# A change to a kernel

A Trainium2 kernel in raw Bass. Each change is traced through the code before it is run; then its result is given, and at the end why.

## The inputs

From the reference program:

~~~python
D_MODEL = 1024
BATCH = 1
SEQ = 256
DEPTH = 2
RET_HEADS = 4
RET_DK = 64
RET_DV = 64
RET_CHUNK = 128
ROPE_BASE = 10000.0
RWKV_HEADS = 6
RWKV_HEAD = 64
RWKV_W = RWKV_HEADS * RWKV_HEAD
DECAY_LORA = 64
AAA_LORA = 64
GATE_LORA = 128
RWKV_GN_EPS = 64e-5
GLA_HEADS = 4
GLA_DK = 48
GLA_DV = 96
GLA_GATE_LORA = 16
GLA_GATE_NORMALIZER = 16.0
GLA_CHUNK = 64
D_MIX = RET_HEADS * RET_DV + RWKV_W + GLA_HEADS * GLA_DV
PEER_HEADS = 8
PEER_NKEYS = 128
PEER_NEXPERTS = PEER_NKEYS * PEER_NKEYS
PEER_QDIM = 256
PEER_QHALF = PEER_QDIM // 2
PEER_TOPK = 16
PEER_BLOCK = 128
NORM_EPS = 1e-6
HEAD_NORM_EPS = 1e-5
RET_SIZES = (RET_HEADS * RET_DK, RET_HEADS * RET_DK, RET_HEADS * RET_DV, RET_HEADS * RET_DV)
RWKV_SIZES = (RWKV_W, RWKV_W, RWKV_W, DECAY_LORA, AAA_LORA, GATE_LORA)
GLA_SIZES = (GLA_HEADS * GLA_DK, GLA_HEADS * GLA_DK, GLA_HEADS * GLA_DV, GLA_GATE_LORA, GLA_HEADS * GLA_DV)
GROUP_SIZES = (sum(RET_SIZES), sum(RWKV_SIZES), sum(GLA_SIZES))
def setup_inputs(seed: int = 0) -> dict:
    key = jax.random.key(seed)
    ks = iter(jax.random.split(key, 32))
    nrm = lambda shape, scale: jax.random.normal(next(ks), shape, jnp.float32) * scale
    L = DEPTH
    return {
        "x": nrm((BATCH, SEQ, D_MODEL), 1.0),
        "norm_mix": 1.0 + nrm((L, D_MODEL), 0.02),
        "norm_ffn": 1.0 + nrm((L, D_MODEL), 0.02),
        "norm_final": 1.0 + nrm((D_MODEL,), 0.02),
        "w_in": nrm((L, D_MODEL, D_IN), D_MODEL ** -0.5),
        "w_out": nrm((L, D_MIX, D_MODEL), D_MIX ** -0.5),
        "rwkv_mu": jax.random.uniform(next(ks), (L, sum(RWKV_SIZES)), jnp.float32),
        "rwkv_w_up": nrm((L, DECAY_LORA, RWKV_W), 0.5 * DECAY_LORA ** -0.5),
        "rwkv_w_bias": jax.random.uniform(next(ks), (L, RWKV_W), jnp.float32, -6.0, 1.0),
        "rwkv_a_up": nrm((L, AAA_LORA, RWKV_W), AAA_LORA ** -0.5),
        "rwkv_a_bias": nrm((L, RWKV_W), 0.5),
        "rwkv_g_up": nrm((L, GATE_LORA, RWKV_W), GATE_LORA ** -0.5),
        "rwkv_k_k": 0.85 + nrm((L, RWKV_W), 0.1),
        "rwkv_k_a": 1.0 + nrm((L, RWKV_W), 0.1),
        "rwkv_r_k": nrm((L, RWKV_HEADS, RWKV_HEAD), 0.1),
        "rwkv_ln_w": 1.0 + nrm((L, RWKV_W), 0.02),
        "rwkv_ln_b": nrm((L, RWKV_W), 0.02),
        "gla_gk_up": nrm((L, GLA_GATE_LORA, GLA_HEADS * GLA_DK), GLA_GATE_LORA ** -0.5),
        "gla_gk_bias": nrm((L, GLA_HEADS * GLA_DK), 0.5),
        "gla_norm_w": 1.0 + nrm((L, GLA_HEADS * GLA_DV), 0.02),
        "peer_w_q": nrm((L, D_MODEL, PEER_HEADS * PEER_QDIM), D_MODEL ** -0.5),
        "peer_sub_keys": nrm((L, PEER_HEADS, 2, PEER_NKEYS, PEER_QHALF), PEER_QHALF ** -0.5),
        "peer_u": nrm((L, PEER_NEXPERTS, D_MODEL), D_MODEL ** -0.5),
        "peer_v": nrm((L, PEER_NEXPERTS, D_MODEL), PEER_TOPK ** -0.5),
    }
def setup_inputs(seed=0):
    import zlib
    import numpy as np
    out = dict(_drawn_inputs(seed))
    spreads = {}
    factors = {'norm_final': 9.046,
     'rwkv_ln_w': 2.903,
     'rwkv_ln_b': 3.049,
     'gla_norm_w': 2.971,
     'norm_ffn': 3.118}
    for name, (base, spread) in spreads.items():
        noise = np.random.default_rng([zlib.crc32(name.encode()), seed]).standard_normal(out[name].shape)
        drawn = base * np.exp(spread * noise) if base else spread * noise
        out[name] = __import__('jax').numpy.asarray(drawn.astype(out[name].dtype))
    for name, factor in factors.items():
        out[name] = (out[name] * factor).astype(out[name].dtype)
    return out
~~~

## The kernel

This version passes the check below. Parts that the changes do not touch are left out, as marked.

~~~python
from contextlib import ExitStack
import numpy as np
import concourse.bass as bass
from concourse import mybir
F32 = mybir.dt.float32
F32R = mybir.dt.float32r
U32 = mybir.dt.uint32
F16 = mybir.dt.float16
I32 = mybir.dt.int32
ALU = mybir.AluOpType
ACT = mybir.ActivationFunctionType
AX = mybir.AxisListType
P = 128
S = 256
NT = S // P
D = 1024
DC = D // P
L = 2
# ... lines 19 to 30 left out
N_BODY, EXP_BODY, FREE, QB = 32, 7, 9, 10
N_QUAD = S // 4
ONES = 5
LATE = 4 * QB
SCRATCH = 75
# ... lines 36 to 41 stand in the diff
LOG_DECAY_SCALE = -float(np.exp(-0.5))
NORM_EPS, HEAD_EPS, GN_EPS = 1e-6, 1e-5, 64e-5
CAND_ROWS = [TOPK // (i + 1) for i in range(TOPK)]
NC = sum(CAND_ROWS)
# ... lines 46 to 62 left out
def trunk(nc, x_in, w_in, w_out, cols, small, rows, norm_final, w_q, keys, u_t, v_t, const, xconst, out):
    with ExitStack() as ctx:
        def sb(name, shape, dt=F32):
            return ctx.enter_context(nc.sbuf_tensor(name, shape, dt))
        layer_sems = []
        def sem(name, per_layer=True):
            s = ctx.enter_context(nc.semaphore(name))
            if per_layer:
                layer_sems.append(s)
# ... lines 72 to 84 stand in the diff
        IDXQ = sb("idx_quads", [P, S // 4, 8], F16)
        GATET = sb("gate_t", [P, S])
        GATEL = sb("gate_t_lo", [P, S])
        IOTAH = sb("iota_half", [P, P], F16)[:, :]
        HOTX = sb("hot_extra", [P, 1024])
        STAT = sb("stat", [P, 96])
        BIGW = 128 * S
        BIG = sb("big", [P, BIGW])
        PS = ctx.enter_context(nc.psum_tensor("ps", [P, 8, 512], F32))
# ... lines 94 to 126 left out
        Y = SIGA.rearrange("p c k n -> p (c k n)")[:, 0:768].rearrange("p (u n) -> p u n", u=12)
# ... lines 128 to 215 left out
        w_hi, w_lo, w_done = sem("w_hi"), sem("w_lo"), sem("w_done")
        q_out, sc_done, sc_out = sem("q_out"), sem("sc_done"), sem("sc_out")
        passed, arrived = sem("passed"), sem("layer_arrived")
        dve_step, act_step, pool_step = sem("dve_step"), sem("act_step"), sem("pool_step")
# ... lines 220 to 225 stand in the diff
        vring = [sem("v0_landed"), sem("v1_landed")]
        v_hi, v_lo, a_hi, a_lo, v_done = sem("v_hi"), sem("v_lo"), sem("a_hi"), sem("a_lo"), sem("v_done")
        v_top, peer_out = sem("v_top"), sem("peer_out")
        final_row, y_ready, y_scaled, stored = (sem(n, False) for n in ("final_row", "y_ready", "y_scaled", "stored"))
        ring_landed = [ring0_landed, ring1_landed]
        def lows_made(i, m):
            return w_lo, 4 * i + m + 1
        def freed(n):
            if n in SPLIT:
                return lows_made(SPLIT.index(n), 3)
            return ring_free, n - N_IN + 1
        def group_done(n):
            return w_done, 4 * SPLIT.index(n) + 4
        def u_lows_made(m, j, few):
# ... lines 240 to 247 stand in the diff
        def _(sp):
            def first_loads(l):
                sp.dma_start(COLS[:, :], cols[l]).then_inc(first_landed, 16)
                sp.dma_start(RING[:, 0, :], w_in[l, 0]).then_inc(first_landed, 16)
            def second_load(l):
                sp.dma_start(RING[:, 1, :], w_in[l, 1]).then_inc(second_landed, 16)
            for t in range(NT):
                sp.dma_start(X[:, t, :], x_in[0, t * P:(t + 1) * P, :]).then_inc(x_landed[t], 16)
            sp.dma_start(KONST[:, :], const).then_inc(const_landed, 16)
            first_loads(0)
            second_load(0)
            sp.sem_inc(go, 1)
            for l in range(L):
                sp.dma_start(XC, xconst).then_inc(params_landed, 16)
                sp.dma_start(SM, small[l]).then_inc(params_landed, 16)
                sp.dma_start(ROWS, rows[l].partition_broadcast(P)).then_inc(params_landed, 16)
                src = ([w_in[l, g] for g in range(N_IN)] + [w_out[l, g] for g in range(N_OUT)]
                       + [w_q[l, g] for g in range(PH)])
                for n in range(2, N_RING):
                    if n == Q_LOAD:
                        sp.wait_ge(ot_done, 2 * NT)
                        sp.dma_start(KEYS, keys[l]).then_inc(keys_landed, 16)
                    sp.wait_ge(*freed(n - 2))
                    sp.dma_start(RING[:, n % 2, :], src[n]).then_inc(ring_landed[n % 2], 16)
                for n in (N_RING - 2, N_RING - 1):
                    i = n % 2
                    sp.wait_ge(*freed(n))
                    sp.dma_start(RING[:, i, :], u_t[l, i]).then_inc(uring[i], 16)
                def next_u(j, few):
                    for i in range(2):
                        sp.wait_ge(*u_lows_made(4 * i + 2, j - 1, few))
                        sp.wait_ge(*u_lows_made(4 * i + 3, j - 1, few))
                        sp.dma_start(RING[:, i, :], u_t[l, 2 * j + i]).then_inc(uring[i], 16)
                for i in range(2):
                    sp.wait_ge(u_lo_pool, 4 * i + 4)
# ... lines 283 to 296 stand in the diff
                        sp.wait_ge(v_lo, 8 * j + 4 * i - 4)
                        sp.dma_start(RING[:, i, :], v_t[l, 2 * j + i]).then_inc(vring[i], 16)
                if l == L - 1:
                    sp.wait_ge(a_lo, 4)
                    sp.dma_start(FROW, norm_final.partition_broadcast(P)).then_inc(final_row, 16)
                else:
                    sp.wait_ge(v_lo, 252)
                    first_loads(l + 1)
                    sp.wait_ge(v_lo, 256)
                    second_load(l + 1)
                    sp.wait_ge(arrived, 4)
                    for s in layer_sems:
                        if s not in early:
                            sp.sem_clear(s)
                    sp.sem_inc(go, 1)
            for t in range(NT):
                sp.wait_ge(y_ready, 2 * t + 2)
                sp.wait_ge(y_scaled, t + 1)
                sp.dma_start(out[0, t * P:(t + 1) * P, :], YOUT[:, t, :]).then_inc(stored, 16)
            sp.wait_ge(stored, 16 * NT)
        @block.tensor
        def _(pe):
            pe.wait_ge(const_landed, 16)
            def turn_h(k):
                for t in range(NT):
                    pe.wait_ge(diag_ready, NT * k + t + 1)
                    for c in range(DC):
                        mm = pe.matmul(PS[:, 4 - 4 * k + c // 2, c % 2 * S + t * P:c % 2 * S + (t + 1) * P], X[:, t, c * P:(c + 1) * P], DIAG[:, t, :],
# ... lines 325 to 327 left out
            def split_products(i, bank, k=None):
                for m in range(4):
                    pe.wait_ge(*lows_made(i, m))
                    w_hi_m = EH[:, m, :].rearrange("p (c n) -> p c n", c=4)
                    w_lo_m = EL[:, m, :].rearrange("p (c n) -> p c n", c=4)
                    o = PS[:, bank, m // 2 * 256:(m // 2 + 1) * 256]
                    for c in range(4):
                        d = 4 * (m % 2) + c
                        if k is not None and m < 2:
                            pe.wait_ge(h_lo, DC * k + d + 1)
                        pe.matmul(o, w_hi_m[:, c, :], HTH[:, d, :], start=d == 0, stop=False)
                        pe.matmul(o, w_hi_m[:, c, :], HTL[:, d, :], start=False, stop=False)
                        mm = pe.matmul(o, w_lo_m[:, c, :], HTH[:, d, :], start=False, stop=d == DC - 1)
                    mm.then_inc(w_done, 1)
            def split_rows(i, bank, half):
                for t in range(NT) if half is None else [half]:
                    o = PS[:, bank, t * 256:(t + 1) * 256]
                    for m in range(4):
                        pe.wait_ge(*lows_made(i, m))
                        w_hi_m = EH[:, m, :].rearrange("p (c n) -> p c n", c=2)
                        w_lo_m = EL[:, m, :].rearrange("p (c n) -> p c n", c=2)
                        for c in range(2):
                            d = 2 * m + c
                            h_hi, h_lo = HTH[:, d, t * P:(t + 1) * P], HTL[:, d, t * P:(t + 1) * P]
                            pe.matmul(o, h_hi, w_hi_m[:, c, :], start=d == 0, stop=False)
                            pe.matmul(o, h_hi, w_lo_m[:, c, :], start=False, stop=False)
                            mm = pe.matmul(o, h_lo, w_hi_m[:, c, :], start=False, stop=d == DC - 1)
# ... lines 355 to 454 left out
            def invert():
                for n, b in enumerate(LEVELS[1:6]):
# ... lines 457 to 464 left out
                    for k in range(NT):
# ... lines 466 to 471 left out
                        for h in range(NH):
                            u = k * NH + h
                            for r in tiles:
                                first = Y[r, u, :].rearrange("p (q a b) -> p q a b", a=2, b=b)[:, :, 0, :]
                                pe.matmul(PS[r, 1 + 2 * k, h * 32:(h + 1) * 32], TB[r, u, :], first, start=True, stop=True)
# ... lines 477 to 495 left out
            def chunks():
# ... lines 497 to 504 left out
                def x_part(k):
                    for h in range(NH):
                        c, r = halves(h)
                        mm = pe.matmul(PS[:, 4 * (h % 2), c * 64:(c + 1) * 64], MASKED[:, k * NH + h, 2, :], VTOK[:, k, h * 64:(h + 1) * 64],
                                       start=k == 0 or c == 0, stop=k == 0, skip_group_check=k == 1)
# ... lines 510 to 538 left out
                for h in range(NH):
                    c, r = halves(h)
                    mm = pe.matmul(PS[:, 4 * (h % 2), c * 64:(c + 1) * 64], AR[r, c, 1, 0, :], STATE[r, c, :], start=False, stop=True, skip_group_check=True)
                mm.then_inc(chunk_x, 1)
                pe.wait_ge(chunk_o_out, 1)
                for h in range(NH):
                    c, r = halves(h)
                    pe.matmul(o_bank(h), AR[r, c, 1, 1, :], STATE[r, c, :], start=c == 0, stop=False, skip_group_check=True)
                for h in range(NH):
                    pe.matmul(o_bank(h), MASKED[:, NH + h, 3, :], VTOK[:, 1, h * 64:(h + 1) * 64], start=False, stop=False, skip_group_check=True)
# ... lines 549 to 551 left out
                for h in range(NH):
                    mm = pe.matmul(o_bank(h), MASKED[:, NH + h, 1, :], XU[:, 1, h * 64:(h + 1) * 64], start=False, stop=True, skip_group_check=True)
# ... lines 554 to 614 left out
            def turn_out(first, last):
                for t in range(NT):
                    for i, c in enumerate(OUT_CHUNKS[first:last]):
                        mm = pe.transpose(PS[:, 2 * t + i // 4, (i % 4) * P:(i % 4 + 1) * P], HN[:, t, c * P:(c + 1) * P], ident)
                    mm.then_inc(ot_done, 1)
            def out_product(i, t, f):
                n = N_IN + i // 2
                pe.wait_ge(ring_landed[n % 2], 16 * (n // 2))
                w = RING[:, n % 2, :].rearrange("p (c n) -> p c n", c=2)
                return pe.matmul(PS[:, 4 + 2 * t + f, :], OT[:, i, t * P:(t + 1) * P], w[:, i % 2, f * 512:(f + 1) * 512],
                                 start=i == 0, stop=i == DC - 1, skip_group_check=True)
# ... lines 626 to 628 left out
            def project_out():
# ... lines 630 to 638 left out
                turn_out(N_EARLY, DC)
# ... lines 640 to 672 left out
            def u_half(m, j, few):
                e, f = m // 2, m % 2
                first = j is None
                if first:
                    pe.wait_ge(u_lo_pool, m + 1)
                else:
                    pe.wait_ge(*u_lows_made(m, j, few))
                if f == 0:
                    if first and e < 2:
                        pe.wait_ge(q_out, PH)
                    elif first:
                        pe.wait_ge(u_act, e - 1)
                    else:
                        pe.wait_ge(u_act, 4 * j + e - 1)
                w_hi = EH[:, m % 4, :].rearrange("p (c n) -> p c n", c=4)
                w_lo = EL[:, m % 4, :].rearrange("p (c n) -> p c n", c=4)
                o = PS[:, 4 + e % 2, 0:S]
                for c in range(4):
                    d = 4 * f + c
                    pe.matmul(o, w_hi[:, c, :], HTH[:, d, :], start=d == 0, stop=False)
# ... lines 693 to 698 stand in the diff
                for t in range(4):
# ... lines 700 to 708 stand in the diff
            def v_half(m, j, first):
                e, f = m // 2, m % 2
                pe.wait_ge(v_lo, 8 * j + m + 1)
                pe.wait_ge(a_lo, 4 * j + e + 1)
                for t in range(NT):
                    o = PS[:, 2 * t + f, :]
                    a_hi_t, a_lo_t = AH[:, e % 2, t * P:(t + 1) * P], AL[:, e % 2, t * P:(t + 1) * P]
                    start = first and e == 0
                    pe.matmul(o, a_hi_t, EH[:, m % 4, :], start=start, stop=False, skip_group_check=True)
                    pe.matmul(o, a_hi_t, EL[:, m % 4, :], start=False, stop=False, skip_group_check=True)
                    mm = pe.matmul(o, a_lo_t, EH[:, m % 4, :], start=False, stop=True, skip_group_check=True)
                mm.then_inc(v_done, 1)
            def v_ending():
                for t in range(NT):
                    for m in range(4, 8):
                        e, f = m // 2, m % 2
                        pe.wait_ge(v_lo, 248 + m + 1)
                        pe.wait_ge(a_lo, 4 * (N_BODY - 1) + e + 1)
                        o = PS[:, 2 * t + f, :]
                        a_hi_t, a_lo_t = AH[:, e % 2, t * P:(t + 1) * P], AL[:, e % 2, t * P:(t + 1) * P]
                        pe.matmul(o, a_hi_t, EH[:, m % 4, :], start=False, stop=False, skip_group_check=True)
                        pe.matmul(o, a_hi_t, EL[:, m % 4, :], start=False, stop=False, skip_group_check=True)
                        mm = pe.matmul(o, a_lo_t, EH[:, m % 4, :], start=False, stop=True, skip_group_check=True)
# ... lines 732 to 735 left out
            for l in range(L):
# ... lines 737 to 794 left out
                for m in range(8):
                    u_half(m, None, True)
                pe.sem_inc(passed, 1)
                with pe.Fori(1, FREE) as j:
                    for m in range(8):
                        u_half(m, j, True)
                for m in range(4):
                    u_half(m, FREE, False)
# ... lines 803 to 809 stand in the diff
                    v_half(m, 0, True)
                with pe.Fori(1, N_BODY - 1) as j:
                    for m in range(8):
                        v_half(m, j, False)
                for m in range(4):
                    v_half(m, N_BODY - 1, False)
# ... lines 816 to 820 left out
        def _(act):
# ... lines 822 to 826 left out
            def squares(k, t, f):
                a = 8 * k + 2 * t + f
                act.activation(SQUARES[k][:, t, f * 512:(f + 1) * 512], X[:, t, f * 512:(f + 1) * 512], ACT.Square, accum_out=STAT[:, a:a + 1]).then_inc(sumsq_ready, 1)
# ... lines 830 to 835 left out
            def h_split(col, k):
                for c in range(DC):
                    if c % 2 == 0:
                        act.wait_ge(h_turned, 4 * k + c // 2 + 1)
                    act.activation(HTH[:, c, :], PS[:, 4 - 4 * k + c // 2, c % 2 * S:(c % 2 + 1) * S], ACT.Identity, scale=COLS[:, col + c:col + c + 1]).then_inc(h_hi, 1)
# ... lines 841 to 846 left out
            def w_high(i, m):
                act.wait_ge(w_done, 4 * i - 3 + m)
                act.copy(EH[:, m, :], RING[:, SPLIT[i] % 2, m * 512:(m + 1) * 512]).then_inc(w_hi, 1)
# ... lines 850 to 853 left out
            def first_split(m):
                act.copy(EH[:, m, :], RING[:, 0, m * 512:(m + 1) * 512]).then_inc(w_hi, 1)
# ... lines 856 to 875 left out
            def u_split(m, j, first):
                if m % 4 == 0:
                    act.wait_ge(uring[m // 4], 16 * (j + 1))
                if first and m < 4:
                    act.wait_ge(w_done, 4 * len(SPLIT) - 3 + m)
                else:
                    act.wait_ge(u_done, 8 * j + m - 3)
                act.copy(EH[:, m % 4, :], RING[:, m // 4, (m % 4) * 512:(m % 4 + 1) * 512]).then_inc(u_hi, 1)
            def u_gelu(e, j):
# ... lines 885 to 893 stand in the diff
            def u_body(j):
                for e in range(4):
                    u_pair(e, j)
# ... lines 897 to 899 left out
            def gate_rows(i, q, first, last):
                if first == 0:
                    act.wait_ge(hot_eq, q + 1)
                for n in range(first, last):
                    gate = (GATET, GATEL)[n // 4][:, bass.ds(4 * q + n % 4, 1)]
                    ins = act.activation(HOT[i][:, 8 + n, :], HOT[i][:, 4 + n % 4, :], ACT.Identity, scale=gate)
                if last == 8:
                    ins.then_inc(hot_gate, 1)
            def u_and_gates(j, quads, last):
                q = 3 * (j - QB)
                def split(m):
                    if m < 8 or not last:
                        u_split(m % 8, j + m // 8, False)
                    else:
                        v_split(m - 8, 0, True)
# ... lines 915 to 942 stand in the diff
                if first and m < 4:
                    act.wait_ge(u_done, 253 + m)
                else:
                    act.wait_ge(v_done, 8 * j + m - 3)
                act.copy(EH[:, m % 4, :], RING[:, m // 4, (m % 4) * 512:(m % 4 + 1) * 512]).then_inc(v_hi, 1)
            def a_split(e, j, first):
                if first and e < 2:
                    if e == 0:
                        act.wait_ge(quad_out, 3 + N_QUAD)
                else:
                    if first and e == 2:
# ... lines 954 to 964 left out
            for l in range(L):
# ... lines 966 to 1092 left out
                for t in range(NT):
                    act.wait_ge(ot_done, NT + t + 1)
                    act.copy(OT[:, N_EARLY:DC, t * P:(t + 1) * P], PS[:, 2 * t, 0:384].rearrange("p (c n) -> p c n", c=3)).then_inc(ot_out, 1)
# ... lines 1096 to 1111 left out
                for t in range(NT):
                    if t == NT - 1:
                        for m in range(4):
                            u_split(m, 0, True)
# ... lines 1116 to 1120 left out
                with act.Fori(1, EXP_BODY) as j:
# ... lines 1122 to 1128 left out
                for e in range(4):
                    u_pair(e, FREE - 1)
                    u_gelu(e, FREE - 1)
                    if e < 3:
                        ones(slice(SCRATCH + 8 * e, SCRATCH + 8 * e + 8), 8)
                u_pair(0, FREE)
                u_gelu(0, FREE)
                u_pair(1, FREE)
                u_gelu(1, FREE)
                u_split(0, FREE + 1, False)
                pair = IDXQ[:, :, :].rearrange("p q (m t) -> p m q t", m=2)
                for i in range(3):
# ... lines 1141 to 1143 left out
                        act.copy(pair[:, 1 - i], src.rearrange("p (q t) -> p q t", t=4)).then_inc(sel_out, 1)
                    else:
                        act.copy(IOTAH, iota).then_inc(sel_out, 1)
                        link(act.activation(GATEH, src, ACT.Identity, scale=GATE_SCALE))
# ... lines 1148 to 1154 stand in the diff
                    gate_rows(i, i, 0, 8)
                with act.Fori(QB, N_BODY - 2) as j:
                    u_and_gates(j, 3, False)
                u_and_gates(N_BODY - 2, 2, False)
                u_and_gates(N_BODY - 1, 0, True)
# ... lines 1160 to 1164 left out
                with act.Fori(1, 32) as j:
# ... lines 1166 to 1188 left out
        def _(dve):
# ... lines 1190 to 1197 left out
            def inverse_norm(k, t):
# ... lines 1199 to 1201 left out
                dve.tensor_scalar(STAT[:, m:m + 1], STAT[:, a:a + 1], STAT[:, a + 1:a + 2], NORM_EPS * D, ALU.add, ALU.add).then_inc(rms_ready, 1)
# ... lines 1203 to 1209 left out
            def h_lows(col, k):
                for c in range(DC):
                    dve.wait_ge(h_hi, DC * k + 2 * (c // 2) + 2)
                    dve.scalar_tensor_tensor(HTL[:, c, :], PS[:, 4 - 4 * k + c // 2, c % 2 * S:(c % 2 + 1) * S], COLS[:, col + c:col + c + 1],
                                             HTH[:, c, :].bitcast(F32), ALU.mult, ALU.subtract).then_inc(h_lo, 1)
            def w_low(i, m):
                dve.wait_ge(w_hi, 4 * i + m + 1)
                dve.tensor_tensor(EL[:, m, :], RING[:, SPLIT[i] % 2, m * 512:(m + 1) * 512], EH[:, m, :].bitcast(F32), ALU.subtract).then_inc(w_lo, 1)
# ... lines 1218 to 1220 left out
            def mix(g):
                dve.wait_ge(proj_out, g + 1)
                r = RAW[:, g % 2, :, :]
                link(dve.tensor_tensor(TMP[:, 0:2, :], r[:, :, 0:256], r[:, :, 1:257], ALU.subtract))
                for b in range(2):
                    n = 2 * g + b
                    if n < 11:
                        ins = dve.scalar_tensor_tensor(FM[:, n, :], TMP[:, b, :], COLS[:, C_MU + n:C_MU + n + 1], r[:, b, 1:257], ALU.mult, ALU.add)
# ... lines 1229 to 1234 left out
            def scans():
# ... lines 1236 to 1238 left out
                for c in range(CT):
                    for k in range(NT):
                        ins = dve.tensor_tensor_scan(CUM[:, c, k, 1:129], XC[:, X_ONES:X_ONES + 1].broadcast_to([P, P]), SIGA[:, c, 0, k * P:(k + 1) * P], 0.0, ALU.mult, ALU.add)
# ... lines 1242 to 1253 left out
            def keys_scaled():
                for c in range(CT):
                    ins = dve.tensor_scalar(KT[:, c, :], SIGA[:, c, 1, :], 1.0, col(C_KA, c), ALU.subtract, ALU.mult)
                link(ins)
                link(dve.scalar_tensor_tensor(KT[:, :, :], KT[:, :, :], 1.0, FM[:, 2:5, :], ALU.add, ALU.mult))
# ... lines 1259 to 1281 left out
            def gla_biases():
                dve.wait_ge(gk_done, 1)
                for b in range(2):
                    ins = dve.tensor_scalar(GB[:, b, :], PS[:, 5, b * 256:(b + 1) * 256], col(C_GB, b), None, ALU.add)
                link(ins)
                dve.sem_inc(gk_out, 1)
            def gla_gates():
                dve.wait_ge(gln_ready, 1)
                link(dve.scalar_tensor_tensor(GX[:, 0, :, :], GB[:, :, :], 0.0, GE[:, 0, :, :], ALU.min, ALU.subtract))
                link(dve.tensor_scalar(GX[:, 0, :, :], GX[:, 0, :, :], 1.0 / 16.0, None, ALU.mult))
                for b in range(2):
                    ins = dve.tensor_tensor_scan(GB[:, b, :], XC[:, X_ONES:X_ONES + 1].broadcast_to([P, S]), GX[:, 0, b, :], 0.0, ALU.mult, ALU.add)
                ins.then_inc(gcum_ready, 1)
            def rwkv_units():
# ... lines 1296 to 1329 left out
                for n, b in enumerate(LEVELS[1:]):
                    if n == 1:
                        dve.wait_ge(sq_ready, 1)
                        dve.tensor_scalar(STAT[:, 64:72], STAT[:, 64:72], 1.0 / RDK, HEAD_EPS, ALU.mult, ALU.add)
                        dve.tensor_scalar(STAT[:, 72:80], STAT[:, 72:80], 1.0 / GDV, HEAD_EPS, ALU.mult, ALU.add).then_inc(hvar_ready, 1)
# ... lines 1335 to 1365 left out
            def rwkv_out():
                dve.wait_ge(chunk_o_out, 2)
                O = HN[:, :, 256:640]
                for t in range(NT):
                    ins = dve.tensor_reduce(STAT[:, 32 + 6 * t:38 + 6 * t], O[:, t, :].rearrange("p (h n) -> p h n", h=NH), AX.X, ALU.add)
                link(ins)
                link(dve.tensor_scalar(STAT[:, 32:44], STAT[:, 32:44], 1.0 / 64, None, ALU.mult))
                for t in range(NT):
                    o = O[:, t, :].rearrange("p (h n) -> p h n", h=NH)
                    ins = dve.tensor_tensor(o, o, STAT[:, 32 + 6 * t:38 + 6 * t].unsqueeze(2).broadcast_to([P, NH, 64]), ALU.subtract)
                link(ins)
                link(dve.tensor_tensor(XB[:, :, :], O, O, ALU.mult))
                link(dve.tensor_reduce(STAT[:, 32:44], XB[:, :, :].rearrange("p t (h n) -> p (t h) n", h=NH), AX.X, ALU.add))
                link(dve.tensor_scalar(STAT[:, 32:44], STAT[:, 32:44], 1.0 / 64, GN_EPS, ALU.mult, ALU.add))
# ... lines 1380 to 1388 left out
                link(dve.tensor_tensor(O, O, GBIAS, ALU.add))
            def rotate(t):
# ... lines 1391 to 1397 left out
                link(dve.tensor_tensor(ROT[:, t, :, 0, :], ROT[:, t, :, 0, :], tmp, ALU.subtract))
                dve.tensor_tensor(ROT[:, t, :, 1, :], z[:, :, 0, :], sin, ALU.mult)
                link(dve.tensor_tensor(tmp, z[:, :, 1, :], cos, ALU.mult))
                link(dve.tensor_tensor(ROT[:, t, :, 1, :], ROT[:, t, :, 1, :], tmp, ALU.add))
# ... lines 1402 to 1425 left out
            def final_products(t, f):
# ... lines 1427 to 1430 left out
                ins = dve.tensor_tensor(YOUT[:, t, s], X[:, t, s], FROW[:, s], ALU.mult)
# ... lines 1432 to 1436 left out
            def few_lows(n):
                for _ in range(n):
                    j, m = 1 + few_made[0] // 2, D_FEW[few_made[0] % 2]
                    few_made[0] += 1
                    u_lows(m, j)
            def topk():
# ... lines 1443 to 1470 left out
                for i in range(8):
                    n = CAND_ROWS[i]
                    dve.tensor_tensor(CAND[:, :, o:o + n], v[:, :, 0, i:i + 1].broadcast_to([P, 16, n]), v[:, :, 1, 0:n], ALU.add)
                    o += n
                rows = ROWC[:, 0, :].unsqueeze(1).broadcast_to([P, 16, 16])
                dve.scalar_tensor_tensor(ROWKEY[:, :, :], rows, 128.0, x[:, :, 0, :], ALU.mult, ALU.add)
                dve.tensor_copy(I2F[:, :, :], x[:, :, 1, 0:1].broadcast_to([P, 16, 16]))
                link(dve.tensor_tensor(CAND[:, :, o:o + 8], v[:, :, 0, 8:16], v[:, :, 1, 0:1].broadcast_to([P, 16, 8]), ALU.add))
# ... lines 1479 to 1497 left out
                link(dve.tensor_tensor(GATE[:, :, :], TOPV[:, :, :], TOPV[:, :, 0:1].broadcast_to([P, 16, 16]), ALU.subtract))
# ... lines 1499 to 1519 left out
                counted(dve.scalar_tensor_tensor(COLN[:, :, :], at, 128.0, PICK[:, :, :], ALU.mult, ALU.subtract))
# ... lines 1521 to 1536 left out
            def gates():
                dve.wait_ge(gexp_ready, 1)
                link(dve.tensor_reduce(STAT[:, 16:32], GATE[:, :, :], AX.X, ALU.add))
                link(dve.reciprocal(STAT[:, 32:48], STAT[:, 16:32]))
                link(dve.tensor_tensor(GATE[:, :, :], GATE[:, :, :], STAT[:, 32:48].unsqueeze(2).broadcast_to([P, 16, 16]), ALU.mult))
                dve.sem_inc(sel_ready, 1)
# ... lines 1543 to 1548 stand in the diff
            def a_lows(e, j):
                dve.wait_ge(a_hi, 4 * j + e + 1)
                dve.tensor_tensor(AL[:, e % 2, :], ACTS[:, 4 * j + e, :], AH[:, e % 2, :].bitcast(F32), ALU.subtract).then_inc(a_lo, 1)
            def hots(i, q, first):
                if not first:
# ... lines 1554 to 1556 left out
            def gated(i, q, multiplied):
                dve.wait_ge(quad_done, q + 1)
                dve.wait_ge(u_mul, 2 + multiplied)
                a = ACTS[:, :, bass.ds(4 * q, 4)]
                dve.scalar_tensor_tensor(a, PS[:, i, :].rearrange("p (t e) -> p e t", t=4), 1.0 / GATE_SCALE, a, ALU.mult, ALU.mult).then_inc(quad_out, 1)
            def u_muls(e, j, quads):
                dve.wait_ge(u_act, 4 * j + e + 1)
                dve.wait_ge(quad_out, 3 + quads)
                a = ACTS[:, bass.ds(4 * j + e, 1), :].rearrange("p a n -> p (a n)")
                dve.tensor_tensor(a, a, PS[:, 6 + e % 2, 0:S], ALU.mult).then_inc(u_mul, 1)
            def u_and_gated(j, quads, next_quads, last):
# ... lines 1568 to 1601 stand in the diff
            w_lows(0)
            dve.wait_ge(rows_made, 2 * TOPK)
            for l in range(L):
                steps[0] = 0
# ... lines 1606 to 1654 left out
                for t in range(NT):
                    for f in range(2):
                        dve.wait_ge(res_done, 4 + 2 * t + f)
                        xs = X[:, t, f * 512:(f + 1) * 512]
                        dve.tensor_tensor(xs, xs, PS[:, 4 + 2 * t + f, :], ALU.add).then_inc(res_out, 1)
# ... lines 1660 to 1670 left out
                few_lows(2 * (FREE - 1) - few_made[0])
                for m in D_MANY:
                    u_lows(m, FREE)
                dve.sem_inc(u_mul, 2)
                dve.sem_inc(quad_out, 3)
                dve.wait_ge(sel_out, 4)
# ... lines 1677 to 1683 stand in the diff
                    u_and_gated(j, 3, 3, False)
                u_and_gated(N_BODY - 2, 3, 1, False)
                u_and_gated(N_BODY - 1, 1, 0, True)
                for m in range(4, 8):
                    if m % 2 == 0:
                        a_lows(m // 2, 0)
                    v_lows(m, 0)
                with dve.Fori(1, 32) as j:
                    for m in range(8):
                        if m % 2 == 0:
                            a_lows(m // 2, j)
                        v_lows(m, j)
                for t in range(NT):
                    for f in range(2):
# ... lines 1698 to 1701 left out
                        xs = X[:, t, f * 512:(f + 1) * 512]
                        dve.tensor_tensor(xs, xs, PS[:, 2 * t + f, :], ALU.add).then_inc(peer_out, 1)
# ... lines 1704 to 1715 left out
                        w_low(0, m)
                    dve.sem_inc(arrived, 1)
        @block.gpsimd
        def _(pool):
# ... lines 1720 to 1725 stand in the diff
                steps[0] += 1
                ins.then_inc(pool_step, 1)
                pool.wait_ge(pool_step, steps[0])
            def blocks(v, n):
                return v.rearrange("p b (q a n) -> p (b q) a n", a=2, n=2 ** (n - 1))
            def level_gates(n):
# ... lines 1732 to 1734 left out
                pool.tensor_tensor(E[:, :, 0, :], ref, B[:, :, 0, :], ALU.subtract)
                pool.tensor_tensor(E[:, :, 1, :], B[:, :, 1, :], ref, ALU.subtract).then_inc(gd_ready, 1)
# ... lines 1737 to 1752 left out
            for l in range(L):
# ... lines 1754 to 1756 left out
                link(pool.tensor_tensor(LOWB, LOWB, LOWS[:, :, 1, :], ALU.add))
                pool.tensor_tensor(UPF, UPF, UPS[:, :, 1, :], ALU.add)
                link(pool.tensor_tensor(EYEB, ident[:, 0:64], ident[:, 64:128], ALU.add))
# ... lines 1760 to 1780 left out
                for t in range(NT):
                    link(pool.tensor_tensor(GBIAS[:, t, :], GBIAS[:, t, :], ROWS[:, 384:768], ALU.add))
# ... lines 1783 to 1787 left out
                for m in range(8):
                    u_lows(m, 0)
                pool.sem_inc(passed, 1)
                with pool.Fori(1, FREE) as j:
                    for m in P_MANY:
                        u_lows(m, j)
                for m in P_FEW:
# ... lines 1795 to 1803 stand in the diff
def constants():
    const = np.zeros((P, N_CONST), np.float32)
    const[:, K_ID:K_ID + P] = np.eye(P)
# ... lines 1807 to 1830 left out
def lay_out(a):
    f = np.float32
    def chunked(w):
        g = w.shape[2] // GC
        return np.ascontiguousarray(w.reshape(L, DC, P, g, GC).transpose(0, 3, 2, 1, 4)).reshape(L, g, P, DC * GC)
    def by_channels(w):
        return np.ascontiguousarray(w.reshape(L, -1, P, DC, 2, P).transpose(0, 1, 2, 4, 3, 5)).reshape(L, -1, P, DC * GC)
# ... lines 1838 to 1848 left out
    w_out = a["w_out"].reshape(L, DC, P, D)[:, OUT_CHUNKS].reshape(L, N_OUT, 2, P, D)
# ... lines 1850 to 1864 left out
    u_t = a["peer_u"].reshape(L, P, 64, 2, DC, P).transpose(0, 2, 5, 3, 4, 1)
    v_t = a["peer_v"].reshape(L, P, 64, 2, D).transpose(0, 2, 1, 3, 4)
    const, xconst = constants()
    return {"x_in": a["x"], "w_in": w_in, "w_out": w_out, "cols": cols, "small": small, "rows": rows, "norm_final": a["norm_final"],
            "w_q": by_channels(chunked(a["peer_w_q"])), "keys": keys, "u_t": u_t.reshape(L, 64, P, 2048), "v_t": v_t.reshape(L, 64, P, 2048),
# ... lines 1870 to 1880 left out
~~~

## The check

Each version is built for the chip and then run in the instruction-level simulator with its race detector on. The run must end, and the outputs must be finite and agree with the reference within bounds. A version can fail by a data race, a semaphore race, a deadlock, NaN or inf, wrong values, a read of memory that it has not written, or a refusal by the build. The simulator fills memory that was never written with NaN and refuses most reads of bytes that still belong to an earlier tile. The race detector takes semaphore waits and drains, with what follows from them, as order. Queue order serves between TensorE's matmuls and transposes, except in the row-tile case below; on another engine it does not order a compute instruction's write after an earlier compute instruction's read, whatever the distance. It also counts as data races, when nothing orders them, two engines on one PSUM bank and 32-partition quadrant, reads included; two matmuls from different row tiles of one tiling mode into one bank and quadrant; and two Pool instructions in which different Q7 cores both read or both write the same 16 partitions, the cores being counted from each operand's start partition. A wait on an engine's compute instruction covers its earlier compute instructions. Most reads of SBUF or PSUM bytes last written under another tensor's name are refused, padding included.

## Change 1, to the kernel above

~~~diff
--- before.py
+++ after.py
@@ -36,6 +36,7 @@
 GATE_SCALE = 2.0 ** 15
 D_FEW, P_MANY = (2, 6), (0, 1, 3, 4, 5, 7)
 D_MANY, P_FEW = (0, 1, 2, 4, 5, 6), (3, 7)
+D_WIDE, P_WIDE, CAST_POOL = (0, 2, 4, 6), (1, 3, 5, 7), (3, 7)
 Q_LOAD = N_IN + N_OUT
 N_RING = Q_LOAD + PH
 SPLIT = [*range(N_IN), *range(Q_LOAD, N_RING)]
@@ -72,13 +73,14 @@
             return s
         X = sb("x_res", [P, NT, D])
         HT = sb("h_t", [P, DC, S])
-        HTH = sb("h_t_hi", [P, DC, S], F32R)
-        HTL = sb("h_t_lo", [P, DC, S], F32R)
+        HS = sb("h_t_split", [P, DC, 2, S], F32R)
+        HTH, HTL = HS[:, :, 0, :], HS[:, :, 1, :]
         RING = sb("w_ring", [P, 2, 2048])
         EH = sb("expert_hi", [P, 4, 512], F32R)
         EL = sb("expert_lo", [P, 4, 512], F32R)
         AH = sb("act_hi", [P, 2, S], F32R)
         AL = sb("act_lo", [P, 2, S], F32R)
+        USUM = sb("u_sums", [P, 2, S])
         KONST = sb("const_sb", [P, N_CONST])
         ROWC = sb("row_consts", [P, 2, TOPK])
         COLS = sb("cols_sb", [P, N_COLS])
@@ -220,6 +222,7 @@
         gdiff_ready, gexp_ready, sel_ready, sel_done, sel_out = sem("gdiff_ready"), sem("gexp_ready"), sem("sel_ready"), sem("sel_done"), sem("sel_out")
         uring = [sem("u0_landed"), sem("u1_landed")]
         u_lo_pool = sem("u_lo_pool")
+        u_hi_pool, u_sum = sem("u_hi_pool"), sem("u_sum")
         u_hi, u_lo, u_done, u_act = sem("u_hi"), sem("u_lo"), sem("u_done"), sem("u_act")
         stage1_done, ones_ready, u_mul = sem("stage1_done"), sem("ones_ready"), sem("u_mul")
         hot_eq, hot_gate, quad_done, quad_out = (sem(n) for n in ("hot_eq", "hot_gate", "quad_done", "quad_out"))
@@ -240,8 +243,14 @@
             if few:
                 return (u_lo, 2 * (j - 1) + D_FEW.index(m) + 1) if m in D_FEW else (u_lo_pool, 8 + 6 * (j - 1) + P_MANY.index(m) + 1)
             if m in D_MANY:
-                return u_lo, 2 * (FREE - 1) + 6 * (j - FREE) + D_MANY.index(m) + 1
-            return u_lo_pool, 8 + 6 * (FREE - 1) + 2 * (j - FREE) + P_FEW.index(m) + 1
+                return u_lo, 2 * (FREE - 1) + D_MANY.index(m) + 1
+            return u_lo_pool, 8 + 6 * (FREE - 1) + P_FEW.index(m) + 1
+        def wide_lows_made(m, j):
+            if m in D_WIDE:
+                return u_lo, 2 * (FREE - 1) + 6 + 4 * (j - QB) + m // 2 + 1
+            return u_lo_pool, 8 + 6 * (FREE - 1) + 2 + 4 * (j - QB) + m // 2 + 1
+        def wide_cast(m, j):
+            return u_hi, 8 * QB + 6 * (j - QB) + m + 1 - (m > 3)
         block = ctx.enter_context(nc.Block())
         early = layer_sems[:layer_sems.index(sc_out) + 1]
         @block.sync
@@ -283,14 +292,18 @@
                     sp.dma_start(RING[:, i, :], u_t[l, 2 + i]).then_inc(uring[i], 16)
                 for j in range(2, FREE + 1):
                     next_u(j, True)
-                for j in range(FREE + 1, N_BODY):
-                    next_u(j, False)
+                next_u(QB, False)
+                for j in range(QB + 1, N_BODY):
+                    for i in range(2):
+                        sp.wait_ge(*wide_lows_made(4 * i + 2, j - 1))
+                        sp.wait_ge(*wide_lows_made(4 * i + 3, j - 1))
+                        sp.dma_start(RING[:, i, :], u_t[l, 2 * j + i]).then_inc(uring[i], 16)
                 sp.wait_ge(passed, 4)
                 for s in early:
                     sp.sem_clear(s)
                 for i in range(2):
-                    sp.wait_ge(*u_lows_made(4 * i + 2, N_BODY - 1, False))
-                    sp.wait_ge(*u_lows_made(4 * i + 3, N_BODY - 1, False))
+                    sp.wait_ge(*wide_lows_made(4 * i + 2, N_BODY - 1))
+                    sp.wait_ge(*wide_lows_made(4 * i + 3, N_BODY - 1))
                     sp.dma_start(RING[:, i, :], v_t[l, i]).then_inc(vring[i], 16)
                 with sp.Fori(1, 32) as j:
                     for i in range(2):
@@ -693,6 +706,21 @@
                     pe.matmul(o, w_hi[:, c, :], HTL[:, d, :], start=False, stop=False)
                     mm = pe.matmul(o, w_lo[:, c, :], HTH[:, d, :], start=False, stop=d == DC - 1)
                 mm.then_inc(u_done, 1)
+            def wide_half(m, j, first):
+                e, f = m // 2, m % 2
+                pe.wait_ge(*wide_lows_made(m, j))
+                if f == 0:
+                    if first and e < 2:
+                        pe.wait_ge(u_act, 4 * QB + e - 1)
+                    else:
+                        pe.wait_ge(u_sum, 4 * (j - QB) + e - 1)
+                w_hi = EH[:, m % 4, :].rearrange("p (c n) -> p c n", c=4)
+                w_lo = EL[:, m % 4, :].rearrange("p (c n) -> p c n", c=4)
+                for c in range(4):
+                    d = 4 * f + c
+                    pe.matmul(PS[:, 4 + e % 2, :], w_hi[:, c, :], HS[:, d, :, :].rearrange("p a n -> p (a n)"), start=d == 0, stop=False, skip_group_check=True)
+                    mm = pe.matmul(PS[:, 4 + e % 2, S:2 * S], w_lo[:, c, :], HTH[:, d, :], start=False, stop=d == DC - 1, skip_group_check=True)
+                mm.then_inc(u_done, 1)
             def quad(i, q):
                 pe.wait_ge(hot_gate, q + 1)
                 pe.wait_ge(quad_out, q + 1)
@@ -700,9 +728,9 @@
                     pe.matmul(PS[:, i, t * P:(t + 1) * P], HOT[i][:, 8 + t, :], HOT[i][:, t, :], start=True, stop=False)
                     mm = pe.matmul(PS[:, i, t * P:(t + 1) * P], HOT[i][:, 12 + t, :], HOT[i][:, t, :], start=False, stop=True)
                 mm.then_inc(quad_done, 1)
-            def u_and_quads(j, after):
+            def u_and_quads(j, after, first=False):
                 for m in range(8):
-                    u_half(m, j, False)
+                    wide_half(m, j, first)
                     if m in after:
                         i = after.index(m)
                         quad(i, 3 * (j - QB) + i)
@@ -803,7 +831,8 @@
                 turn_sel()
                 for m in range(4, 8):
                     u_half(m, FREE, False)
-                with pe.Fori(QB, N_BODY - 1) as j:
+                u_and_quads(QB, (1, 4, 6), True)
+                with pe.Fori(QB + 1, N_BODY - 1) as j:
                     u_and_quads(j, (1, 4, 6))
                 u_and_quads(N_BODY - 1, (1,))
                 for m in range(8):
@@ -885,9 +914,9 @@
                 act.wait_ge(u_done, 8 * j + 2 * e + 2)
                 act.activation(ACTS[:, 4 * j + e, :], PS[:, 4 + e % 2, 0:S], ACT.Gelu).then_inc(u_act, 1)
             def u_gelu_late(e, j):
-                act.wait_ge(u_done, 8 * j + 2 * e + 2)
+                act.wait_ge(u_sum, 4 * (j - QB) + e + 1)
                 act.wait_ge(u_mul, 4 * (j - QB) + e + 1)
-                act.activation(PS[:, 6 + e % 2, 0:S], PS[:, 4 + e % 2, 0:S], ACT.Gelu).then_inc(u_act, 1)
+                act.activation(PS[:, 6 + e % 2, 0:S], USUM[:, e % 2, :], ACT.Gelu).then_inc(u_act, 1)
             def u_pair(e, j):
                 for m in (2 * e + 4, 2 * e + 5):
                     u_split(m % 8, j + m // 8, False)
@@ -915,28 +944,35 @@
                         if m % 2 == 0:
                             a_split((m - 8) // 2, 0, True)
                 split(4)
+                if quads:
+                    gate_rows(2, q + 2, 0, 4)
                 split(5)
                 u_gelu_late(0, j)
                 if quads:
-                    gate_rows(2, q + 2, 0, 6)
+                    gate_rows(2, q + 2, 4, 8)
                 split(6)
+                if quads:
+                    gate_rows(0, q + 3, 0, 3)
                 u_gelu_late(1, j)
-                split(7)
-                if quads:
-                    gate_rows(2, q + 2, 6, 8)
-                    gate_rows(0, q + 3, 0, 4)
+                if last:
+                    split(8)
+                    split(9)
+                    u_gelu_late(2, j)
+                    split(10)
+                    u_gelu_late(3, j)
+                    split(11)
+                    return
+                gate_rows(0, q + 3, 3, 6)
                 split(8)
+                gate_rows(0, q + 3, 6, 8)
                 split(9)
                 u_gelu_late(2, j)
-                if quads:
-                    gate_rows(0, q + 3, 4, 8)
+                split(10)
                 if quads == 3:
-                    gate_rows(1, q + 4, 0, 2)
-                split(10)
+                    gate_rows(1, q + 4, 0, 6)
                 u_gelu_late(3, j)
-                split(11)
                 if quads == 3:
-                    gate_rows(1, q + 4, 2, 8)
+                    gate_rows(1, q + 4, 6, 8)
             def v_split(m, j, first):
                 if m % 4 == 0:
                     act.wait_ge(vring[m // 4], 16 * (j + 1))
@@ -1148,7 +1184,7 @@
                         act.copy(GATET[:, :], GATEH).then_inc(sel_out, 1)
                 u_split(1, FREE + 1, False)
                 u_gelu(2, FREE)
-                u_pair(3, FREE)
+                u_split(2, QB, False)
                 u_gelu(3, FREE)
                 act.wait_ge(sel_out, 5)
                 for i in range(2):
@@ -1543,6 +1579,13 @@
             def u_lows(m, j):
                 dve.wait_ge(u_hi, 8 * j + m + 1)
                 dve.tensor_tensor(EL[:, m % 4, :], RING[:, m // 4, (m % 4) * 512:(m % 4 + 1) * 512], EH[:, m % 4, :].bitcast(F32), ALU.subtract).then_inc(u_lo, 1)
+            def wide_lows(m, j):
+                dve.wait_ge(*wide_cast(m, j))
+                dve.tensor_tensor(EL[:, m % 4, :], RING[:, m // 4, (m % 4) * 512:(m % 4 + 1) * 512], EH[:, m % 4, :].bitcast(F32), ALU.subtract).then_inc(u_lo, 1)
+            def u_sums(e, j):
+                dve.wait_ge(u_done, 8 * j + 2 * e + 2)
+                dve.wait_ge(u_act, 4 * j + e - 1)
+                dve.tensor_reduce(USUM[:, e % 2, :], PS[:, 4 + e % 2, :].rearrange("p (a n) -> p n a", a=2), AX.X, ALU.add).then_inc(u_sum, 1)
             def v_lows(m, j):
                 dve.wait_ge(v_hi, 8 * j + m + 1)
                 dve.tensor_tensor(EL[:, m % 4, :], RING[:, m // 4, (m % 4) * 512:(m % 4 + 1) * 512], EH[:, m % 4, :].bitcast(F32), ALU.subtract).then_inc(v_lo, 1)
@@ -1568,34 +1611,39 @@
                 q, done = 3 * (j - QB), 4 * (j - QB)
                 def quad_step(i):
                     if i < quads:
-                        gated(i, q + i, done + i)
+                        gated(i, q + i, done + (0, 2, 3)[i])
                 def hot_step(i):
                     if i < next_quads:
                         hots(i, q + 3 + i, False)
-                def next_lows(m):
-                    if not last:
-                        u_lows(m, j + 1)
-                    else:
-                        v_lows(m, 0)
-                        if m % 2 == 0:
-                            a_lows(m // 2, 0)
-                u_lows(4, j)
-                u_lows(5, j)
+                wide_lows(4, j)
+                u_sums(0, j)
                 quad_step(0)
                 hot_step(0)
-                u_lows(6, j)
                 u_muls(0, j, q + min(1, quads))
+                wide_lows(6, j)
+                u_sums(1, j)
+                u_muls(1, j, q + min(1, quads))
                 quad_step(1)
-                next_lows(0)
+                if last:
+                    v_lows(0, 0)
+                    a_lows(0, 0)
+                else:
+                    wide_lows(0, j + 1)
+                u_sums(2, j)
                 hot_step(1)
-                u_muls(1, j, q + min(2, quads))
-                next_lows(1)
+                if last:
+                    v_lows(1, 0)
+                u_muls(2, j, q + min(2, quads))
                 quad_step(2)
-                next_lows(2)
-                hot_step(2)
-                u_muls(2, j, q + quads)
+                if last:
+                    v_lows(2, 0)
+                    a_lows(1, 0)
+                else:
+                    wide_lows(2, j + 1)
+                u_sums(3, j)
                 if last:
                     v_lows(3, 0)
+                hot_step(2)
                 u_muls(3, j, q + quads)
             for t in range(NT):
                 scaled_diagonal(0, t)
@@ -1677,7 +1725,8 @@
                 dve.scalar_tensor_tensor(GATEL[:, :], PS[:, 2, 0:S], GATE_SCALE, GATET[:, :], ALU.mult, ALU.subtract).then_inc(sel_out, 1)
                 for i in range(3):
                     hots(i, i, True)
-                    u_lows(i, QB)
+                    if i < 2:
+                        wide_lows(2 * i, QB)
                 dve.wait_ge(ones_ready, EXP_BODY + 4)
                 dve.wait_ge(u_act, LATE)
                 with dve.Fori(QB, N_BODY - 2) as j:
@@ -1720,6 +1769,16 @@
             pool.wait_ge(const_landed, 16)
             def u_lows(m, j):
                 pool.wait_ge(u_hi, 8 * j + m + 1)
+                pool.tensor_tensor(EL[:, m % 4, :], RING[:, m // 4, (m % 4) * 512:(m % 4 + 1) * 512], EH[:, m % 4, :].bitcast(F32), ALU.subtract).then_inc(u_lo_pool, 1)
+            def wide_cast_pool(m, j):
+                pool.wait_ge(uring[m // 4], 16 * (j + 1))
+                pool.wait_ge(u_done, 8 * j + m - 3)
+                pool.tensor_copy(EH[:, m % 4, :], RING[:, m // 4, (m % 4) * 512:(m % 4 + 1) * 512]).then_inc(u_hi_pool, 1)
+            def wide_lows(m, j):
+                if m in CAST_POOL:
+                    pool.wait_ge(u_hi_pool, 2 * (j - QB) + m // 4 + 1)
+                else:
+                    pool.wait_ge(*wide_cast(m, j))
                 pool.tensor_tensor(EL[:, m % 4, :], RING[:, m // 4, (m % 4) * 512:(m % 4 + 1) * 512], EH[:, m % 4, :].bitcast(F32), ALU.subtract).then_inc(u_lo_pool, 1)
             steps = [0]
             def link(ins):
@@ -1795,9 +1854,11 @@
                     u_lows(m, FREE)
                 pool.wait_ge(sel_ready, 1)
                 pool.memset(ACTS[:, STAGE1:128, :], 1.0).then_inc(ones_ready, 1)
-                with pool.Fori(QB, N_BODY) as j:
-                    for m in P_FEW:
-                        u_lows(m, j)
+                for j in range(QB, N_BODY):
+                    for m in P_WIDE:
+                        if m in CAST_POOL:
+                            wide_cast_pool(m, j)
+                        wide_lows(m, j)
                 if l < L - 1:
                     pool.sem_inc(arrived, 1)
                     pool.wait_ge(go, l + 2)
~~~

### Trace

1. Hunks in order.
- Constants `D_WIDE`, `P_WIDE`, `CAST_POOL`.
- `HTH`/`HTL` become views of `HS` [P, DC, 2, S]; new `USUM` [P, 2, S], 2 KiB per partition.
- New semaphores `u_hi_pool`, `u_sum`.
- Without `few`, `u_lows_made` keeps j = FREE only; `wide_lows_made`, `wide_cast` are new.
- SP: ring loads for j = 11..31 and the first v loads wait on wide counts.
- PE: `wide_half` into whole banks 4/5; j = 10 peeled.
- ACT: `u_gelu_late` reads `USUM`; gate rows regrouped; casts of m = 3, 7 dropped.
- DVE: `wide_lows`, `u_sums`, reordered `u_and_gated`.
- Pool: casts m = 3, 7 and lows 1, 3, 5, 7, unrolled.

2. `HS`: do `HTH[:, c, :]` and `HS[:, d, :, :].rearrange("p a n -> p (a n)")` name the right bytes? For one d, hi occupies elements 0..255 and lo 256..511, contiguous, so the 512-wide moving operand is [hi | lo]. Writers `h_split` and `h_lows` go through these views of the same tensor. Printed uses are index slices; a flattening in the omitted lines cannot be judged.

3. Space. Known tensors per partition: X 8, HT 8, HS 16, RING 16, EH 8, EL 8, AH and AL 4, USUM 2, IDXQ 1, GATET and GATEL 2, IOTAH 0.25, HOTX 4, STAT 0.375, ROWC 0.125, BIG 128: 205.75 KiB. In bytes, 210688, against about 212992 usable per the Trainium skill's SBUF page. `N_CONST` and `N_COLS` are left out; they have about 2,100 bytes together. Identity plus an iota would be 1 KiB. The total cannot be formed, and a small risk stays.

4. `u_hi` counts. ACT makes 8 per j for j = 0..9, giving 80. Then `u_split(0)`, `(1)`, `(2, QB)` give 81, 82, 83; body 10 gives splits 4, 5, 6 = 84, 85, 86, and splits 8, 9, 10 = 87, 88, 89. `wide_cast(4, 10)` = 80+4+1-1 = 84; `wide_cast(0, 11)` = 87; `wide_cast(6, 31)` = 80+126+6 = 212. All agree with issue order.

5. `u_lo`: 16 from j = 1..8 plus 6 at FREE = 22. DVE then makes 0 and 2 of j = 10 (23, 24), then 4, 6 (25, 26), then 0, 2 of 11 (27, 28). `wide_lows_made(4, 10)` = 22+2+1 = 25. `u_lo_pool`: 8+48+2 = 58, then 1, 3, 5, 7 = 59..62; `wide_lows_made(7, 10)` = 58+3+1 = 62. `u_hi_pool`: m = 3 waits 1, m = 7 waits 2, then 3 and 4 at j = 11. Closed.

6. EH slot 3 is now written by Pool. m = 3, j = 10 waits `u_done` 80, half 7 of j = 9, the last reader of the slot. m = 7 waits 84, half 3 of j = 10. Pool's own lows reading the slot preceded those halves. The lows wait for `u_hi_pool`, so Pool's read after its own write has a completion wait. The copy is SBUF to SBUF, an operation the GPSIMD page lists, with the F32R output type that Pool's subtraction already gives `EL`. Residuals are taken against whatever was stored.

7. Ring reuse. The load of j+1 into slot 0 waits DVE's low 2 (covering 0) and Pool's low 3 (covering 1 and cast 3). ACT casts 0, 1, 2 precede DVE's low 2 through `u_hi`. Slot 1 is likewise covered by 6 and 7. Pool's cast waits `uring[m // 4]` at 16*(j+1), and the next load cannot be issued before that cast's lows. Closed, also for the first v loads.

8. PSUM in `wide_half`. At d = 0 a start matmul writes all 512 columns: clears the bank's bits and sets all columns. The low product then adds at S:2S; later d add everywhere. Columns 0:S never see stop; the PSUM page says stop has no observable effect, and `skip_group_check=True` is set. Left plus right is hi·hi + hi·lo + lo·hi, the former sum. `u_sums` adds them through a [P, 256, 2] view with one PSUM input and F32 output. Legal.

9. Bank order. First e = 0 waits `u_act` 39 (gelu 2 of j = 9, bank 4), e = 1 waits 40 (bank 5). e = 2 at j = 10 waits `u_sum` 1; j = 11, e = 0 waits 3, e = 1 waits 4: each the last reader of its bank. `USUM[e % 2]` is rewritten after `u_act` 4j+e-1, exactly gelu e-2. Gelu into bank 6+e%2 waits `u_mul` 4(j-10)+e+1, where the initial 2 makes this multiply e-2. No overlap of engines in one bank.

10. ACTS read-modify-writes on DVE. `gated` waits 2+done+(0, 2, 3): before them stand 0, 2 and 3 multiplies of the body. Multiplies 0, 1, 2, 3 wait quads 1, 1, 2, 3, matching gates issued before. At j = 31 with quads = 1 all wait q+1. Closed.

11. Could body j block? PE halves 0, 1 need DVE's 0 and Pool's 1 from before. ACT split 4 needs half 0; gelu 0 needs `u_sums(0)`, behind DVE's low 4 only. Gate rows of HOT[0] need `hot_step(0)`, which needs quad(0) after half 1. Gelu 1 needs `u_sums(1)`, behind multiply 0 (gelu 0, issued) and low 6 (split 6, issued before gelu 1). Gelu 2 needs `u_sums(2)`, behind multiply 1, quad 1 and low 0 of j+1 (split 8, issued). Quad 1's gates come from the previous ACT body. Rows of HOT[1] need `hot_step(1)`, before multiply 2. Gelu 3 needs `u_sums(3)`, behind quad 2 (its gates precede split 6) and low 2 of j+1 (split 10, issued). `hot_step(2)` follows and feeds only the next body. Pool's cast 7 needs only half 3.

12. First trip: DVE low 2 waits `u_split(2, QB)`, which stands before `gate_rows(0, 0)` on ACT and needs half 6 of FREE. It does not need a gate. No cycle.

13. Last trip j = 31: splits 8..11 are `v_split` 0..3 waiting `u_done` 253..256. `v_lows(0)` and `a_lows(0)` stand before `u_sums(2)`; ACT makes split 8 before gelu 2. `v_lows(1)` precedes multiply 2; split 9 precedes gelu 2. `v_lows(3)` stands after `u_sums(3)`; ACT's split 11 follows gelu 3, which needs `u_sums(3)` and multiply 1 only. No cycle. `a_split(0)` waits quad_out 67, satisfied by the early `quad_step(0)`. EH[3] written by `v_split(3)` follows half 7.

14. Quad totals. PE: 21 bodies of 3 plus 1 = 64. ACT: 2 + 60 + 2 = 64. The split row ranges 0-4-8, 0-3-6-8 and 0-6-8 each cover eight rows, wait once at 0 and increment once at 8.

15. Clears: both new semaphores are declared after `sc_out`, so they are not in `early`; they are cleared after `arrived` 4, with Pool's increment after its loop. `pe`, `act` and `dve` finish their uses before the v phase.

16. Weighing: no count, order or cycle fails. The riskiest new access is the DVE reduction of a full bank against the next start matmul, closed by `pe.wait_ge(u_sum, 4 * (j - QB) + e - 1)`. What remains is the unseen space total and unseen uses of `HTH`. The forecast is a pass.

Verdict before the run: it passes the check (chance of passing: 83 in 100).

### Result

The version passed the check. It also gave the right result on a Trainium2 chip.

## Why change 1 passed

A near version failed with a data race:

~~~text
PsumBankConflict: PSUM bank conflict (core 0): PE WRITE(ps) and the earlier Activation READ(ps) both use PSUM bank 3, partitions 0-31, and nothing orders them: the earlier instruction is Activation instruction #1105 and engine PE is only synchronized with Activation instructions through #1104.
Prior Instruction I-8170 : ACT Activation wait:S[u_mul]>=87 out=[dt.float32@ps_set+3072:[[4096, 128], [1, 256]]] in=[dt.float32@ps_set+1536:[[4096, 128], [1, 256]], 0, 1, 0] func=ActivationFunctionType.Gelu  update:S[u_act]++1
[cut]
~~~

From that version to this one:

~~~diff
--- before.py
+++ after.py
@@ -81,4 +81,5 @@
         AH = sb("act_hi", [P, 2, S], F32R)
         AL = sb("act_lo", [P, 2, S], F32R)
+        USUM = sb("u_sums", [P, 2, S])
         KONST = sb("const_sb", [P, N_CONST])
         ROWC = sb("row_consts", [P, 2, TOPK])
@@ -916,5 +917,5 @@
                 act.wait_ge(u_sum, 4 * (j - QB) + e + 1)
                 act.wait_ge(u_mul, 4 * (j - QB) + e + 1)
-                act.activation(PS[:, 6 + e % 2, 0:S], PS[:, 3, e % 2 * S:(e % 2 + 1) * S], ACT.Gelu).then_inc(u_act, 1)
+                act.activation(PS[:, 6 + e % 2, 0:S], USUM[:, e % 2, :], ACT.Gelu).then_inc(u_act, 1)
             def u_pair(e, j):
                 for m in (2 * e + 4, 2 * e + 5):
@@ -1585,5 +1586,5 @@
                 dve.wait_ge(u_done, 8 * j + 2 * e + 2)
                 dve.wait_ge(u_act, 4 * j + e - 1)
-                dve.tensor_reduce(PS[:, 3, e % 2 * S:(e % 2 + 1) * S], PS[:, 4 + e % 2, :].rearrange("p (a n) -> p n a", a=2), AX.X, ALU.add).then_inc(u_sum, 1)
+                dve.tensor_reduce(USUM[:, e % 2, :], PS[:, 4 + e % 2, :].rearrange("p (a n) -> p n a", a=2), AX.X, ALU.add).then_inc(u_sum, 1)
             def v_lows(m, j):
                 dve.wait_ge(v_hi, 8 * j + m + 1)
@@ -1854,5 +1855,5 @@
                 pool.wait_ge(sel_ready, 1)
                 pool.memset(ACTS[:, STAGE1:128, :], 1.0).then_inc(ones_ready, 1)
-                with pool.Fori(QB, N_BODY) as j:
+                for j in range(QB, N_BODY):
                     for m in P_WIDE:
                         if m in CAST_POOL:
~~~

The place most easily broken is the hand-over from the last expert body to the v phase.

At j = 31 ACT issues `split(8)`, `split(9)`, `u_gelu_late(2, j)`. PE's first write to bank 3 there is `v_half(1, 0, True)` with t = 1, f = 1. It waits `v_lo` 2 and `a_lo` 1. `v_lows(1, 0)` waits only `v_hi` 2, the cast of `split(9)`. Nothing makes PE wait for the gelu behind it.

The near version kept the sums in `PS[:, 3, ...]`. Its message names that gelu: `S[u_mul]>=87` is 4*21 + 2 + 1, so e = 2, j = 31, and the input at +1536 is bank 3. PE is synchronized only through #1104, likely the `split(9)` cast. The message does not name the PE instruction; `v_half(1, 0, True)` is likely.

This version reads `USUM[:, e % 2, :]` in SBUF, which PE never touches. The late gelus then use PSUM banks 6 and 7 only, and `v_half` uses 0 to 3. Reuse of `USUM` is held by `dve.wait_ge(u_act, 4 * j + e - 1)`, the count of gelu e-2.

The deciding rule, two engines on one bank and quadrant with reads included, comes from the message. The Trainium skill's PSUM page agrees and reports the collision on silicon.

The trace in hindsight. The forecast was right. Steps 8 and 9 carried it: the full-bank products, their reader, and the reuse of `USUM` and banks 4 to 7.

Step 15, "`pe`, `act` and `dve` finish their uses before the v phase", is false. At j = 31 gelu 3 waits `u_sum` 88 after `v_split` 0 to 2, and `u_sums(3, j)` follows `v_lows` 0 to 2. The clear is still safe, after `v_lo` 256 and `arrived` 4. This overlap is where the near version raced, and no step compared it with PE's v banks.

Step 11, "cast 7 needs only half 3", is false: it also waits `uring[1]` and stands behind Pool's low 5, which needs ACT's cast 5. No cycle follows.

Steps 2 and 3 rested on left-out lines; the build settles the space total, and the passed check settles the uses of `HTH`.

To carry over. When a change puts an intermediate result in PSUM or moves it out, check the last trip against the next phase's first matmuls into that bank: a wait met by an engine's earlier instruction does not cover its later read.
